# A change to a kernel

A Trainium2 kernel in raw Bass for eight cores. Each change is traced through the code before it is run; then its result is given, and at the end why.

## The inputs

From the reference program:

~~~python
D_MODEL = 1024
BATCH = 4
SEQ = 8192
DEPTH = 1
CHUNK = 64
MIX_WIDTH = D_MODEL
CONV_WIDTH = D_MODEL // 2
CONV_HEADS = 8
CONV_K = 31
GMLP_WIDTH = D_MODEL // 2
GMLP_HEADS = 8
GMLP_HEAD_DIM = GMLP_WIDTH // GMLP_HEADS
GMLP_CHUNK = 2 * CHUNK
IN_WIDTH = 2 * CONV_WIDTH + 2 * GMLP_WIDTH
D_FF = 2816
FFN_CONV_K = 3
NORM_EPS = 1e-6
LN_EPS = 1e-5
kernel_name = "hybrid_conformer_gmlp_convffn_block"
def setup_inputs(seed: int = 0) -> dict:
    key = jax.random.key(seed)
    ks = jax.random.split(key, 24)
    f32 = jnp.float32
    nrm = lambda k, s, scale: jax.random.normal(k, s, f32) * scale
    L = DEPTH
    return {
        "x": jax.random.normal(ks[0], (BATCH, SEQ, D_MODEL), f32),
        "mix_norm_g": 1.0 + nrm(ks[1], (L, D_MODEL), 0.02),
        "w_in": nrm(ks[2], (L, D_MODEL, IN_WIDTH), D_MODEL ** -0.5),
        "b_in": nrm(ks[3], (L, IN_WIDTH), 0.02),
        "conv_a_w": nrm(ks[4], (L, CONV_K, CONV_WIDTH), CONV_K ** -0.5),
        "conv_a_b": nrm(ks[5], (L, CONV_WIDTH), 0.02),
        "ln_a_g": 1.0 + nrm(ks[6], (L, CONV_WIDTH), 0.02),
        "ln_a_b": nrm(ks[7], (L, CONV_WIDTH), 0.02),
        "ln_b_g": 1.0 + nrm(ks[8], (L, GMLP_WIDTH), 0.02),
        "ln_b_b": nrm(ks[9], (L, GMLP_WIDTH), 0.02),
        "w_spatial": nrm(ks[10], (L, GMLP_HEADS, GMLP_CHUNK, GMLP_CHUNK), GMLP_CHUNK ** -0.5),
        "b_spatial": 1.0 + nrm(ks[11], (L, GMLP_HEADS, GMLP_CHUNK), 0.02),
        "w_out": nrm(ks[12], (L, MIX_WIDTH, D_MODEL), MIX_WIDTH ** -0.5),
        "ffn_norm_g": 1.0 + nrm(ks[13], (L, D_MODEL), 0.02),
        "w_up": nrm(ks[14], (L, D_MODEL, 2 * D_FF), D_MODEL ** -0.5),
        "conv_f_w": nrm(ks[15], (L, FFN_CONV_K, 2 * D_FF), FFN_CONV_K ** -0.5),
        "conv_f_b": nrm(ks[16], (L, 2 * D_FF), 0.02),
        "w_down": nrm(ks[17], (L, D_FF, D_MODEL), D_FF ** -0.5),
        "final_norm_g": 1.0 + nrm(ks[18], (D_MODEL,), 0.02),
    }
~~~

## The kernel

This version passes the check below. Parts that the changes do not touch are left out, as marked.

~~~python
import numpy as np
from contextlib import ExitStack
import concourse.bass as bass
import concourse.mybir as mybir
from concourse.bass_utils import run_bass_kernel_spmd
F32 = mybir.dt.float32
BF16 = mybir.dt.bfloat16
AF = mybir.ActivationFunctionType
ALU = mybir.AluOpType
NCORES = 8
D = 1024
SEQ = 8192
TOK = 4096
HALO = 128
TT = 512
NT = TOK // TT
DFF = 2816
NFC = DFF // 128
KD = D // 128
RMS_EPS = 1e-6
LN_EPS = 1e-5
NSLOT = 4
NSET = 3
NX = 3
SLOT_EL = 4608
CONV_K = 31
NPH = 4
NSH = 9
MB = TT // NPH
C_G1, C_G2, C_G3 = 0, 8, 16
C_BIN = 24
C_CB = 36
C_LAG = 40
C_LAB = 44
C_LBG = 48
C_LBB = 52
C_CFW = 56
C_CFB = C_CFW + 132
C_HM = C_CFB + 44
C_EPSR = C_HM + 1
C_EPSL = C_EPSR + 1
NV = C_EPSL + 1
U_OUT, U_UP, U_DN, U_CV, NUNIT = 4, 6, 17, 25, 29
def unit_el(u):
    return 4096 if u < U_DN else 11 * 256 if u < U_CV else 4 * NSH * 128
def unit_of(item):
    s = item[0]
    if s in ("G", "V"):
        return item[2] // 2
    if s == "B":
        return 2
    if s == "U":
        return 3
    if s == "O":
        return U_OUT + item[2] // 4
    if s == "up":
        return U_UP + item[2] // 2
    if s == "dn":
        return U_DN + 2 * item[2] + item[3]
    if s == "C":
        return U_CV + item[2]
    return None
def make_plan(nt):
    p = []
    both = (0, 1)
    p += [("sq1", 0), ("st1", 0), ("r1", 0), ("y1", 0, range(8))]
    p += [("rs", c) for c in range(4)]
    p += [("sq1", 1), ("st1", 1), ("r1", 1), ("y1", 1, range(8))]
    for c in (0, 2):
        for m in both:
            p += [("G", m, c), ("G", m, c + 1), ("sig", m, c), ("sig", m, c + 1)]
            p += [("V", m, c), ("V", m, c + 1), ("glu", m, c), ("glu", m, c + 1)]
    p += [("ainw", 1), ("cw", 0), ("cw", 1)]
    p += [("B", 0, 0), ("vb", 0, 0), ("B", 1, 0), ("vb", 1, 0), ("B", 1, 1), ("vb", 1, 1), ("B", 1, 2), ("vb", 1, 2),
          ("B", 1, 3), ("vb", 1, 3)]
    p += [("ainr", 1)]
    p += [("U", 0, c) for c in range(4)] + [("U", 1, c) for c in range(4)]
    p += [("gel", 0, (0,), range(4)), ("gel", 1, range(4), range(4))]
    p += [("cw", 2), ("bn", 0, 0), ("rstd", 0), ("bn", 1, 0), ("bn", 1, 1), ("bn", 1, 2), ("bn", 1, 3), ("rstd", 1)]
    p += [("cw", 3), ("vln", 0), ("vln", 1)]
    p += [("C", 0, 0), ("C", 1, 0), ("cev", 0, 0), ("cev", 1, 0), ("C", 0, 1), ("C", 1, 1), ("cev", 0, 1), ("cev", 1, 1)]
    p += [("bkw", 1, 0)]
    p += [("C", 0, 2), ("C", 1, 2), ("cev", 0, 2), ("cev", 1, 2), ("C", 0, 3), ("C", 1, 3), ("cev", 0, 3), ("cev", 1, 3)]
    p += [("S", m, c) for m in both for c in range(4)] + [("mb", m, c) for m in both for c in range(4)]
    p += [("bkw", 1, 1), ("bkr", 1, 0), ("bkw", 0, 0), ("bkr", 1, 1), ("bkr", 0, 0)]
    if nt >= 2:
        p += [("x", 2)]
    p += [("ylc", 1, 0), ("ylc", 1, 1), ("ylc", 0, 0), ("ME", 0), ("ME", 1)]
    p += [("lna", 0), ("ra", 0), ("lnb", 0), ("sil", 0), ("lna", 1), ("ra", 1), ("lnb", 1), ("sil", 1)]
    if nt >= 2:
        p += [("sq1", 2)]
    for u in (0, 4):
        for m in both:
            for k in range(u, u + 4):
                p += [("O", m, k), ("xa", m, k)]
    if nt >= 2:
        p += [("st1", 2), ("r1", 2), ("y1", 2, range(8)), ("hcp", 2)]
    p += [("sq2", 0), ("st2", 0), ("r2", 0), ("y2", 0), ("sq2", 1), ("st2", 1), ("r2", 1), ("y2", 1)]
    if nt >= 3:
        p += [("x", 3)]
    for f in range(1, nt + 1):
        m, t = f + 1, f + 2
        mix = m <= nt
        p += [("cor", f)] if f > 1 else []
        for j in range(NFC):
            p += [("up", f, j)]
            if f == 1:
                p += [("bh", f, j)]
            if f > 1:
                if j == 0:
                    p += [("sq3", f - 1, (6, 7))]
                elif j == 1:
                    p += [("st3", f - 1), ("r3", f - 1)]
                elif 2 <= j < 6:
                    p += [("fin", f - 1, 2 * j - 4), ("fin", f - 1, 2 * j - 3)]
                elif j == 7 and t <= nt:
                    p += [("x", t)]
            if mix:
                p += {
                    0: [("G", m, 0), ("G", m, 1), ("sig", m, 0), ("sig", m, 1)],
                    1: [("V", m, 0), ("glu", m, 0)],
                    2: [("V", m, 1), ("glu", m, 1)],
                    3: [("G", m, 2), ("G", m, 3), ("sig", m, 2), ("sig", m, 3)],
                    4: [("V", m, 2), ("glu", m, 2)],
                    5: [("V", m, 3), ("glu", m, 3)],
                    6: [("B", m, 0), ("vb", m, 0), ("ainw", m)],
                    7: [("B", m, 1), ("vb", m, 1)],
                    8: [("ainr", m), ("U", m, 0), ("U", m, 1), ("gel", m, (0, 1), (0, 1))],
                    9: [("B", m, 2), ("vb", m, 2), ("bn", m, 0), ("bn", m, 1)],
                    10: [("B", m, 3), ("vb", m, 3)],
                    11: [("U", m, 2), ("U", m, 3), ("gel", m, (2, 3), (2, 3))],
                    12: [("bn", m, 2), ("bn", m, 3), ("rstd", m), ("C", m, 0)],
                    13: [("vln", m), ("cev", m, 0), ("C", m, 1), ("cev", m, 1)],
                    14: [("S", m, 0), ("S", m, 1), ("mb", m, 0), ("mb", m, 1)],
                    15: [("bkw", m, 0), ("C", m, 2), ("cev", m, 2)],
                    16: [("S", m, 2), ("S", m, 3), ("mb", m, 2), ("mb", m, 3), ("bkr", m, 0)],
                    17: [("C", m, 3), ("cev", m, 3)],
                    18: [("bkw", m, 1), ("ylc", m, 0)],
                    19: [("bkr", m, 1)],
                    20: [("ylc", m, 1)],
                }.get(j, [])
        p += [("sq1", t)] if t <= nt else []
        p += [("dn", f, 0, 0), ("dn", f, 1, 0), ("dn", f, 0, 1), ("xd", f, 0)]
        if mix:
            p += [("ME", m)]
            p += [("st1", t), ("r1", t)] if t <= nt else []
            p += [("lna", m), ("ra", m), ("lnb", m), ("sil", m)]
        p += [("dn", f, 1, 1), ("xd", f, 1)]
        if mix:
            p += [("hcp", t)] if t <= nt else []
            for k in range(KD):
                p += [("O", m, k), ("xa", m, k)]
                p += [("y1", t, (k,))] if t <= nt else []
            p += [("sq2", m)]
        p += [("dn", f, 2, 0)]
        if mix:
            p += [("st2", m), ("r2", m), ("y2", m)]
        p += [("dn", f, 2, 1), ("xd", f, 2), ("sq3", f, range(6)), ("dn", f, 3, 0), ("dn", f, 3, 1), ("xd", f, 3)]
    p += [("sq3", nt, (6, 7)), ("st3", nt), ("r3", nt)] + [("fin", nt, k) for k in range(KD)]
    return p
def unit_uses(plan):
    uses = []
    for it in plan:
        u = unit_of(it)
        if u is not None and (u, max(it[1], 1)) not in uses:
            uses.append((u, max(it[1], 1)))
    return uses
def psum_banks(plan):
    banks, i, n = {}, 0, 8
    for it in plan:
        if it[0] == "up" and n == 8:
            i, n = 0, 4
        if it[0] in ("st1", "st2", "st3", "rs", "G", "V", "B", "U", "S", "C", "O", "ME", "bh"):
            for part in range(2 if it[0] == "ME" else 1):
                banks[it + (part,)] = (8 - n) + i % n
                i += 1
    return banks
def n_v(m, b):
    return b + 1 if m == 0 else 1 + 4 * (m - 1) + b + 1
def n_a(m, c):
    return (4 * (c // 2) + 2 * m + c % 2 if m < 2 else 4 * m + c) + 1
def n_cv(m, c):
    return (2 * c + m if m < 2 else 4 * m + c) + 1
def n_o(m, k):
    return (8 * (k // 4) + 4 * m + k % 4 if m < 2 else 8 * m + k) + 1
def n_pair(f, j):
    return (f - 1) * NFC + j
def build_nc(nt=NT):
    nc = bass.Bass("TRN2", target_bir_lowering=False)
    dt = nc.dram_tensor
    x0_d = dt("x0", [128, KD, HALO], F32, kind="ExternalInput").ap()
    xt_d = dt("xt", [nt, 128, KD, TT], F32, kind="ExternalInput").ap()
    wio_d = dt("wio", [U_UP, 128, 4096], F32, kind="ExternalInput").ap()
    wup_d = dt("wup", [U_DN - U_UP, 128, 4096], F32, kind="ExternalInput").ap()
    wdn_d = dt("wdn", [U_CV - U_DN, 128, 2816], F32, kind="ExternalInput").ap()
    vecs_d = dt("vecs", [128, NV], F32, kind="ExternalInput").ap()
    bv_d = dt("bv", [128, 512], F32, kind="ExternalInput").ap()
    wsT_d = dt("wsT", [128, 8, 128], F32, kind="ExternalInput").ap()
    mask_d = dt("maskT", [128, 128], F32, kind="ExternalInput").ap()
    bs_d = dt("bs", [128, 4, 128], F32, kind="ExternalInput").ap()
    caw_d = dt("caw", [128, 16, NSH, NPH], F32, kind="ExternalInput").ap()
    same_d = dt("same", [128, 32], F32, kind="ExternalInput").ap()
    out_d = dt("out", [nt, 128, KD, TT], F32, kind="ExternalOutput").ap()
    kept_d = [dt(f"kept{u}", [128, unit_el(u)], BF16, kind="Internal").ap() for u in range(NUNIT)]
    abn_d = dt("abn", [NPH, 32, 16, 8 + MB], BF16, kind="Internal").ap()
    cbn_d = dt("cbn", [2, NPH, 128, 2, MB], F32, kind="Internal").ap()
    cbh_d = dt("cbh", [128, NPH, 4], F32, kind="Internal").ap()
    plan = make_plan(nt)
    uses = unit_uses(plan)
    use_no = {key: n for n, key in enumerate(uses)}
    bank_no = psum_banks(plan)
    cast_val, keep_val, load_val = {}, {}, {}
    casts, keeps, loads = [0] * NSLOT, [0] * NSLOT, [0] * NSLOT
    for n, (u, m) in enumerate(uses):
        sl = n % NSLOT
        if m > 1:
            loads[sl] += 16
            load_val[n] = loads[sl]
        else:
            keeps[sl] += 16
            keep_val[n] = keeps[sl]
            if u < U_CV:
                casts[sl] += 16
                cast_val[n] = casts[sl]
    with ExitStack() as es:
        sem = lambda name: es.enter_context(nc.semaphore(name))
        sb = lambda name, shape, dtp: es.enter_context(nc.sbuf_tensor(name, shape, dtp))
        ring = [sb(f"ring{i}", [128, SLOT_EL], BF16) for i in range(NSLOT)]
        xbuf = [sb(f"xb{i}", [128, KD, TT], F32) for i in range(NX)]
        y = sb("y", [128, KD, TT], BF16)
        y1 = sb("y1", [128, KD, TT], BF16)
        mx = sb("mx", [128, KD, TT], BF16)
        sq = sb("sq", [128, KD, TT], BF16)
        a = sb("a", [128, 4, NPH, 8 + MB], BF16)
        aph = sb("aph", [128, 16, 8 + MB], BF16)
        th = [sb(f"th{i}", [128, TT], F32) for i in range(2)]
        cu = sb("cu", [128, 4, TT], F32)
        vt = sb("vt", [128, 4, 512], F32)
        vb = sb("vb", [128, 4, 512], BF16)
        st_r = sb("st_r", [128, TT], F32)
        st_mu = sb("st_mu", [128, TT], F32)
# ... lines 242 to 260 left out
        guh = sb("guh", [128, 4, 4], F32)
        cvh_t = sb("cvh", [128, 4, 4], F32)
        cuh_t = sb("cuh", [128, 4, 4], F32)
        cvh, cuh = (t[:].rearrange("x q c -> x c q") for t in (cvh_t, cuh_t))
        ych = sb("ych", [128, KD, 4], BF16)
        mxh = sb("mxh", [128, KD, 4], BF16)
        bagh = sb("bagh", [128, 1, 2], F32)
        rsbh = sb("rsbh", [128, 1], F32)
        ps = es.enter_context(nc.psum_tensor("ps", [128, 8, 512], F32))
        y1h = g[:, 0:2, :].rearrange("p a (b t) -> p (a b) t", t=128)
        vbh = g[:, 2:3, :]
        caw = acc[0][:].rearrange("p a t -> p (a t)")[:, 0:16 * NSH * NPH].rearrange("p (g d q) -> p g d q", g=16, d=NSH)
        wsT = acc[1][:].rearrange("p a (b t) -> p (a b) t", t=128)
        maskT = acc[2][:, 0, 0:128]
# ... lines 275 to 277 left out
        xl = [[sem(f"xl{i}{h}") for h in range(2)] for i in range(NX)]
        wl = [sem(f"wl{i}") for i in range(NSLOT)]
        wc = [sem(f"wc{i}") for i in range(NSLOT)]
        wk = [sem(f"wk{i}") for i in range(NSLOT)]
        s_ainw, s_ain = sem("s_ainw"), sem("s_ain")
        s_bkw, s_bk = [sem("s_bkw0"), sem("s_bkw1")], [sem("s_bk0"), sem("s_bk1")]
        s_bkhw, s_bkh = sem("s_bkhw"), sem("s_bkh")
        ost = [sem(f"ost{i}") for i in range(4)]
        pe_r1, pe_r2, pe_r3, pe_rs = sem("pe_r1"), sem("pe_r2"), sem("pe_r3"), sem("pe_rs")
# ... lines 287 to 294 left out
        d_on, d_bsb, d_y1, d_yh, d_y2, d_fin = (sem("d_on"), sem("d_bsb"), sem("d_y1"), sem("d_yh"), sem("d_y2"),
                                                sem("d_fin"))
        d_a, d_vt, d_bag, d_vl, d_mb = sem("d_a"), sem("d_vt"), sem("d_bag"), sem("d_vl"), sem("d_mb")
        d_cw, d_cc, d_hc, d_var, d_ln, d_xa = (sem("d_cw"), sem("d_cc"), sem("d_hc"), sem("d_var"), sem("d_ln"),
                                               sem("d_xa"))
        d_cg, d_cv, d_xd, d_own = sem("d_cg"), sem("d_cv"), sem("d_xd"), sem("d_own")
        p_ms, p_rs, p_add, p_g = sem("p_ms"), sem("p_rs"), sem("p_add"), sem("p_g")
        block = es.enter_context(nc.Block())
        vcol = lambda c: vecs[:, c:c + 1]
        slotv = lambda sl: ring[sl][:, 0:4096].rearrange("p (k e) -> p k e", k=KD)
        width1 = lambda m: HALO if m == 0 else TT
        acols = lambda m: slice(HALO - 32, HALO) if m == 0 else slice(0, TT)
        ocols = lambda m: slice(HALO - 4, HALO) if m == 0 else slice(0, TT)
        na = lambda m: 32 if m == 0 else TT
        no = lambda m: 4 if m == 0 else TT
        y1_of = lambda m: y1h if m == 0 else y1
        a_of = lambda m: a[:, :, :, 0:8] if m == 0 else a[:, :, :, 8:8 + MB]
        vt_of = lambda m: vth if m == 0 else vt
        vb_of = lambda m: vbh if m == 0 else vb
        gu_of = lambda m: guh if m == 0 else cu
        cv_of = lambda m: cvh if m == 0 else vt
        cu_of = lambda m: cuh if m == 0 else cu
        yc_of = lambda m: ych if m == 0 else y1
        mx_of = lambda m: mxh if m == 0 else mx
        x_of = lambda m: xbuf[m % NX]
        ffn_bank = lambda n: 2 * (n % 2)
        ffn_no = lambda f, i: 26 * (f - 1) + i
        def unit_done(u, m):
            if u < 2:
                return pe_v, n_a(m, 2 * u + 1)
            if u == 2:
                return pe_b, n_v(m, 3)
            if u == 3:
                return pe_u, 4 * m + 4
            if u < U_UP:
                return pe_o, n_o(m, 4 * (u - U_OUT) + 3)
            if u < U_DN:
                j = 2 * (u - U_UP) + 1
                return (pe_bh, j + 1) if m == 1 else (pe_up, 2 * n_pair(m, j) + 2)
            if u < U_CV:
                s, h = divmod(u - U_DN, 2)
                return (pe_dh, 4 * (m - 1) + s + 1) if h == 0 else (pe_dn, 8 * (m - 1) + 2 * s + 2)
            return pe_c, n_cv(m, u - U_CV)
        def pe(e):
            started = set()
            held = {}
            def weights(it):
                key = (unit_of(it), max(it[1], 1))
                n = use_no[key]
                if key not in started:
                    started.add(key)
                    if n in load_val:
                        e.wait_ge(wl[n % NSLOT], load_val[n])
                    elif n in cast_val:
                        e.wait_ge(wc[n % NSLOT], cast_val[n])
                    else:
                        e.wait_ge(d_cw, key[0] - U_CV + 1)
                return n % NSLOT
            def bank(b, sem_read, value):
                if b in held:
                    e.wait_ge(*held[b])
                held[b] = (sem_read, value)
                return ps[:, b, :]
            for it in plan:
                s, m = it[0], it[1]
                b0 = bank_no.get(it + (0,))
                if s in ("st1", "st2", "st3"):
                    ready, rd, done, n, W, src = {
                        "st1": (a_q1, a_r1, pe_r1, m + 1, width1(m), sq),
                        "st2": (a_q2, a_r2, pe_r2, m + 1, no(m), sq),
                        "st3": (a_q3, a_r3, pe_r3, m, TT, mx)}[s]
                    if s == "st1" and m == 0:
                        e.wait_ge(d_on, 1)
                    e.wait_ge(ready, n)
# ... lines 369 to 380 left out
                elif s in ("G", "V", "U"):
# ... lines 382 to 385 left out
                    W = cols.stop - cols.start
                    rd, done = {"G": (a_th, pe_g), "V": (d_a, pe_v), "U": (a_gu, pe_u)}[s]
                    o = bank(b0, rd, 4 * m + c + 1 if s == "U" else n_a(m, c))
                    for k in range(KD):
                        if s == "G" and c == 0:
                            e.wait_ge(d_y1, 8 * m + k + 1)
                        i = e.matmul(o[:, 0:W], sv[:, k, col:col + 128], y1_of(m)[:, k, cols],
# ... lines 393 to 413 left out
                elif s == "C":
                    ch = it[2]
                    sl = weights(it)
                    if ch == 0:
                        e.wait_ge(s_ain, 16 * max(m, 1))
                    o = bank(b0, d_cc, n_cv(m, ch))
                    for q in range(4):
# ... lines 421 to 428 left out
                elif s == "ME":
                    e.wait_ge(a_yc, 2 * max(m, 1) + 2)
                    for part in range(2):
                        o = bank(bank_no[it + (part,)], d_var, m + 1)
# ... lines 433 to 436 left out
                elif s == "O":
                    k = it[2]
                    sv = slotv(weights(it))
                    if k == 0:
                        e.wait_ge(d_mb, 4 * m + 4)
                    o = bank(b0, d_xa, n_o(m, k))
                    for n, kk in enumerate((4, 5, 6, 7, 0, 1, 2, 3)):
# ... lines 444 to 489 left out
        def act(e):
            own = [0]
            def rsqrt(out, in_, eps, ready):
                own[0] += 1
                e.activation(out=out, in_=in_, func=AF.Ln, bias=vcol(eps), scale=1.0).then_inc(a_own, 1)
                e.wait_ge(a_own, own[0])
                e.activation(out=out, in_=out, func=AF.Exp, scale=-0.5).then_inc(ready, 1)
            def silu(q):
                ag = acc[q % NSET][:, 0, :]
                e.wait_ge(p_add, q + 1)
                e.activation(out=ag, in_=ag, func=AF.Silu).then_inc(a_si, 1)
            for it in plan:
# ... lines 502 to 541 left out
                elif s == "ylc":
# ... lines 543 to 545 left out
                    else:
                        e.wait_ge(s_bk[h], 16 * m)
                    if h == 0:
                        e.wait_ge(pe_u, 4 * m + 4)
# ... lines 550 to 569 left out
                elif s == "sq2":
                    if m == 0:
                        e.wait_ge(pe_r1, min(nt, 2) + 1)
                    elif m == 1 or m == nt:
                        e.wait_ge(pe_r2, m)
# ... lines 575 to 580 left out
                elif s == "r2":
                    if m == 0:
                        e.wait_ge(d_y1, 8 * min(nt, 2) + 8)
                    elif m == 1:
                        e.wait_ge(d_yh, 1)
# ... lines 586 to 625 left out
                elif s == "r3":
                    if m < nt:
                        e.wait_ge(d_y2, 8 * (m + 1))
                    elif nt > 1:
                        e.wait_ge(d_fin, 8 * (nt - 1))
                    e.wait_ge(pe_r3, m)
                    rsqrt(st_r[:], ps[:, bank_no[("st3", m, 0)], :], C_EPSR, a_r3)
        def dve(e):
            own = [0]
            def mine(i):
                own[0] += 1
                i.then_inc(d_own, 1)
            def own_done():
                e.wait_ge(d_own, own[0])
            def corrections(f, j0, j1):
                cur = uh[f % 2][:, j0:j1, :, :]
                cor = corr[:, j0:j1, :, :]
                tmp = ctmp[:, j0:j1, :]
                w0v = vecs[:, C_CFW:C_CFW + 44].rearrange("p (v j) -> p j v", v=2)[:, j0:j1, :]
                w1v = vecs[:, C_CFW + 44:C_CFW + 88].rearrange("p (v j) -> p j v", v=2)[:, j0:j1, :]
                mine(e.tensor_tensor(out=cor[:, :, :, 0], in0=cur[:, :, :, 0], in1=w0v, op=ALU.mult))
                mine(e.tensor_tensor(out=tmp, in0=cur[:, :, :, 1], in1=w1v, op=ALU.mult))
                mine(e.tensor_tensor(out=cor[:, :, :, 1], in0=cur[:, :, :, 1], in1=w0v, op=ALU.mult))
                own_done()
                mine(e.tensor_tensor(out=cor[:, :, :, 0], in0=cor[:, :, :, 0], in1=tmp, op=ALU.add))
                own_done()
            mine(e.memset(onesm[:], 1.0 / D))
            e.memset(ones5[:], 1.0 / 512).then_inc(d_on, 1)
            for it in plan:
# ... lines 655 to 685 left out
                    i = e.scalar_tensor_tensor(out=ac, in0=pm(ps[:, bank_no[("V", m, c, 0)], 0:na(m)]),
                                               scalar=vcol(C_BIN + c), in1=pm(th[c % 2][:, 0:na(m)]),
                                               op0=ALU.add, op1=ALU.mult)
# ... lines 689 to 693 left out
                elif s == "vb":
                    b = it[2]
                    e.wait_ge(pe_b, n_v(m, b))
                    if m >= 2 and b == 0:
                        e.wait_ge(s_bkw[0], 64 * (m - 1))
                        e.wait_ge(s_bkw[1], 64 * (m - 1))
                    if m == 0:
                        e.wait_ge(cst2, 96)
                    e.tensor_tensor(out=vt_of(m)[:, b, :], in0=ps[:, bank_no[("B", m, b, 0)], :], in1=bv[:],
                                    op=ALU.add).then_inc(d_vt, 1)
# ... lines 704 to 719 left out
                elif s == "mb":
# ... lines 721 to 734 left out
                    e.tensor_tensor(out=mx_of(m)[:, 4 + c, :], in0=tmp, in1=gu_of(m)[:, c, :],
                                    op=ALU.mult).then_inc(d_mb, 1)
                elif s == "cw":
                    ch = it[1]
                    n = use_no[(U_CV + ch, 1)]
                    sl = n % NSLOT
                    e.wait_ge(cst2, 96)
                    e.wait_ge(*unit_done(*uses[n - NSLOT]))
                    e.wait_ge(wk[sl], keep_val[n - NSLOT])
                    for q in range(4):
                        w = ring[sl][:, q * NSH * 128:(q + 1) * NSH * 128].rearrange("x (d p c) -> x d p c", d=NSH, p=NPH)
# ... lines 746 to 749 left out
                elif s == "cev":
                    ch = it[2]
                    e.wait_ge(pe_c, n_cv(m, ch))
                    if ch == 0:
                        e.wait_ge(d_vl, m + 1)
                    e.tensor_copy(out=cv_of(m)[:, ch, :],
                                  in_=ps[:, bank_no[("C", m, ch, 0)], 0:no(m)]).then_inc(d_cc, 1)
                elif s == "hcp":
                    e.wait_ge(s_ainw, 64 * (m - 1))
                    e.tensor_copy(out=a[:, :, :, 0:8], in_=a[:, :, :, MB:MB + 8]).then_inc(d_hc, 1)
                elif s == "lna":
                    W = no(m)
                    e.wait_ge(pe_me, m + 1)
                    mine(e.tensor_copy(out=st_mu[:, 0:W], in_=ps[:, bank_no[("ME", m, 0)], 0:W]))
# ... lines 764 to 766 left out
                    e.tensor_tensor(out=st_t[:, 0:W], in0=ps[:, bank_no[("ME", m, 1)], 0:W], in1=st_t[:, 0:W],
                                    op=ALU.subtract).then_inc(d_var, 1)
                elif s == "lnb":
                    W = no(m)
                    if m == 0:
                        e.wait_ge(s_bkh, 16)
                    else:
                        for h in range(2):
                            e.wait_ge(s_bk[h], 16 * m)
                    for c in range(4):
                        mine(e.scalar_tensor_tensor(out=cu_of(m)[:, c, :], in0=cu_of(m)[:, c, :], scalar=vcol(C_CB + c),
# ... lines 778 to 789 left out
                elif s == "y2":
                    e.wait_ge(a_r2, m + 1)
                    if m == 0:
# ... lines 793 to 796 left out
                        own_done()
                        e.tensor_scalar(out=yh[:], in0=yh[:], scalar1=vcol(C_HM), scalar2=None,
                                        op0=ALU.mult).then_inc(d_yh, 1)
                    else:
# ... lines 801 to 806 left out
                elif s == "up":
                    j = it[2]
                    q = n_pair(m, j)
                    bb = ffn_bank(ffn_no(m, j))
                    acg = acc[q % NSET]
                    tap = lambda t, v: vcol(C_CFW + 44 * t + v * NFC + j)
                    if m == 1:
                        e.wait_ge(a_uh, j + 1)
# ... lines 815 to 821 left out
                    e.tensor_tensor(out=acg[:, :, 0:2], in0=acg[:, :, 0:2], in1=corr[:, j, :, :],
                                    op=ALU.add).then_inc(d_cg, 1)
                    if m < nt:
                        mine(e.tensor_copy(out=uh[(m + 1) % 2][:, j, :, :], in_=ps[:, bb:bb + 2, TT - 2:TT]))
                    own_done()
# ... lines 827 to 829 left out
                elif s == "xd":
                    sw = it[2]
                    for i in range(2):
                        k = 2 * sw + i
                        e.wait_ge(pe_dn, 8 * (m - 1) + k + 1)
                        xk = x_of(m)[:, k, :]
                        e.tensor_tensor(out=xk, in0=xk, in1=ps[:, ffn_bank(ffn_no(m, NFC + sw)) + i, :],
                                        op=ALU.add).then_inc(d_xd, 1)
                elif s == "fin":
# ... lines 839 to 843 left out
        def pool(e):
            def gate(q, j):
                acg = acc[q % NSET]
                e.wait_ge(a_si, q + 1)
                e.wait_ge(d_cv, q + 1)
                e.tensor_tensor(out=g[:, j, :], in0=acg[:, 0, :], in1=acg[:, 1, :], op=ALU.mult).then_inc(p_g, 1)
            cast = [0]
            def casts(upto):
                while cast[0] < min(upto + 1, len(uses)):
                    n = cast[0]
                    cast[0] += 1
                    if n not in cast_val:
                        continue
                    u, sl = uses[n][0], n % NSLOT
                    if n >= NSLOT:
                        e.wait_ge(*unit_done(*uses[n - NSLOT]))
                        if n - NSLOT in keep_val:
                            e.wait_ge(wk[sl], keep_val[n - NSLOT])
                    src = wio_d[u] if u < U_UP else wup_d[u - U_UP] if u < U_DN else wdn_d[u - U_DN]
                    e.dma_start(out=ring[sl][:, 0:unit_el(u)], in_=src).then_inc(wc[sl], 16)
            casts(NSLOT - 1)
            e.memset(half[:], -0.5).then_inc(p_ms, 1)
            for it in plan:
                s, m = it[0], it[1]
                u = unit_of(it)
                if u is not None:
                    casts(use_no[(u, max(m, 1))] + NSLOT - 1)
                if s == "rstd":
                    nb = 1 if m == 0 else 4
                    bg, rs = (bagh, rsbh) if m == 0 else (bag, rsb)
                    e.wait_ge(d_bag, n_v(m, nb - 1))
                    if m == 0:
                        e.wait_ge(p_ms, 1)
                    var = bg[:, :, 1]
                    e.tensor_scalar(out=var, in0=var, scalar1=LN_EPS, scalar2=1.0, op0=ALU.add,
                                    op1=ALU.mult).then_inc(p_ms, 1)
                    e.wait_ge(p_ms, m + 2)
                    e.tensor_tensor(out=rs[:], in0=var, in1=half[:, 0:nb], op=ALU.pow).then_inc(p_rs, 1)
                elif s == "up":
                    j = it[2]
                    q = n_pair(m, j)
                    ag = acc[q % NSET][:, 0, :]
                    e.wait_ge(d_cg, q + 1)
                    e.tensor_tensor(out=ag[:, 1:TT], in0=ag[:, 1:TT], in1=bbuf[q % 2][:, 0:TT - 1],
                                    op=ALU.add).then_inc(p_add, 1)
                    if j > 0:
                        gate(q - 1, j - 1)
                    if j == NFC - 1:
                        gate(q, j)
        def sp(e):
            nk, nl = [0], [0]
            def keep(upto):
                while nk[0] < min(upto + 1, len(uses)):
                    n = nk[0]
                    nk[0] += 1
                    if n not in keep_val:
                        continue
                    u, sl = uses[n][0], n % NSLOT
                    if n in cast_val:
                        e.wait_ge(wc[sl], cast_val[n])
                    else:
                        e.wait_ge(d_cw, u - U_CV + 1)
                    e.dma_start(out=kept_d[u], in_=ring[sl][:, 0:unit_el(u)]).then_inc(wk[sl], 16)
            def load(upto):
                while nl[0] < min(upto + 1, len(uses)):
                    n = nl[0]
                    nl[0] += 1
                    if n not in load_val:
                        continue
                    (u, m), sl = uses[n], n % NSLOT
                    if m == 2:
                        first = use_no[(u, 1)]
                        e.wait_ge(wk[first % NSLOT], keep_val[first])
                    e.wait_ge(*unit_done(*uses[n - NSLOT]))
                    if n - NSLOT in keep_val:
                        e.wait_ge(wk[sl], keep_val[n - NSLOT])
                    e.dma_start(out=ring[sl][:, 0:unit_el(u)], in_=kept_d[u]).then_inc(wl[sl], 16)
            def load_x(m):
                W = HALO if m == 0 else TT
                src = x0_d if m == 0 else xt_d[m - 1]
                for h in range(2):
                    if m == 3:
                        e.wait_ge(d_yh, 1)
                    elif m > 3:
                        for i in (2 * h, 2 * h + 1):
                            e.wait_ge(ost[i], 16 * (m - 3))
                    e.dma_start(out=x_of(m)[:, 4 * h:4 * h + 4, 0:W],
                                in_=src[:, 4 * h:4 * h + 4, :]).then_inc(xl[m % NX][h], 16)
            load_x(0)
            load_x(1)
            e.dma_start(out=vecs[:], in_=vecs_d).then_inc(cst, 16)
            for o, i in ((caw, caw_d), (same, same_d), (wsT, wsT_d), (maskT, mask_d), (bsb[:], bs_d), (bv[:], bv_d)):
                e.dma_start(out=o, in_=i).then_inc(cst2, 16)
            for it in plan:
                s, m = it[0], it[1]
                u = unit_of(it)
                if u is not None:
                    n = use_no[(u, max(m, 1))]
                    keep(n + 1)
                    load(n + NSLOT - 1)
                if s == "x":
                    load_x(m)
                elif s == "ainw":
                    e.wait_ge(d_a, n_a(m, 3))
                    if m >= 2:
                        e.wait_ge(s_ain, 16 * (m - 1))
                    for q in range(4):
                        e.dma_start(out=abn_d.rearrange("p c (h q) m -> q c h p m", q=4)[q],
                                    in_=a[32 * q:32 * q + 32, :, :, :]).then_inc(s_ainw, 16)
                elif s == "ainr":
                    e.wait_ge(s_ainw, 64 * m)
                    if m >= 2:
                        e.wait_ge(pe_c, 4 * m)
                    e.dma_start(out=aph[:], in_=abn_d.rearrange("p c g m -> (p c) g m")).then_inc(s_ain, 16)
                elif s == "bkw":
                    h = it[2]
                    if m == 0:
                        e.wait_ge(d_cc, n_cv(0, 3))
                        for p in range(NPH):
                            e.dma_start(out=cbh_d.rearrange("(q c) p h -> p c q h", q=4)[p],
                                        in_=cvh_t[32 * p:32 * p + 32, :, :]).then_inc(s_bkhw, 16)
                        continue
                    e.wait_ge(d_cc, n_cv(m, 2 * h + 1))
                    if m >= 2:
                        e.wait_ge(s_bk[h], 16 * (m - 1))
                    for p in range(NPH):
                        e.dma_start(out=cbn_d[h, p].rearrange("(q c) h m -> c h q m", q=4),
                                    in_=vt[32 * p:32 * p + 32, 2 * h:2 * h + 2, :].rearrange(
                                        "c h (q m) -> c h q m", q=4)).then_inc(s_bkw[h], 16)
                elif s == "bkr":
                    h = it[2]
                    if m == 0:
                        e.wait_ge(s_bkhw, 64)
                        e.dma_start(out=cuh_t[:], in_=cbh_d).then_inc(s_bkh, 16)
                        continue
                    e.wait_ge(s_bkw[h], 64 * m)
                    e.wait_ge(d_mb, 4 * m + 2 * h + 2)
                    e.dma_start(out=cu[:, 2 * h:2 * h + 2, :].rearrange("x h (p m) -> x h p m", p=NPH),
                                in_=cbn_d[h].rearrange("p x h m -> x h p m")).then_inc(s_bk[h], 16)
                elif s == "fin":
                    k = it[2]
                    if k % 2:
                        e.wait_ge(d_fin, 8 * (m - 1) + k + 1)
                        e.dma_start(out=out_d[m - 1][:, k - 1:k + 1, :],
                                    in_=x_of(m)[:, k - 1:k + 1, :]).then_inc(ost[k // 2], 16)
            for i in range(4):
                e.wait_ge(ost[i], 16 * nt)
        block.tensor(pe)
        block.scalar(act)
        block.vector(dve)
        block.gpsimd(pool)
        block.sync(sp)
    return nc
def _host_inputs(x, mix_norm_g, w_in, b_in, conv_a_w, conv_a_b, ln_a_g, ln_a_b, ln_b_g, ln_b_b,
                 w_spatial, b_spatial, w_out, ffn_norm_g, w_up, conv_f_w, conv_f_b, w_down, final_norm_g):
    f = lambda v: np.asarray(v, dtype=np.float32)
    x = f(x)
    col = lambda v, n: f(v).reshape(n, 128).T
    vecs = np.zeros((128, NV), np.float32)
    vecs[:, C_G1:C_G1 + 8] = col(mix_norm_g[0], 8)
    vecs[:, C_G2:C_G2 + 8] = col(ffn_norm_g[0], 8)
    vecs[:, C_G3:C_G3 + 8] = col(final_norm_g, 8)
    vecs[:, C_BIN:C_BIN + 12] = col(f(b_in[0])[:1536], 12)
    vecs[:, C_CB:C_CB + 4] = col(conv_a_b[0], 4)
# ... lines 1008 to 1017 left out
    w = f(conv_a_w[0])
    caw = np.zeros((NPH, 32, 16, NSH, NPH), np.float32)
    for p in range(NPH):
        for d in range(NSH):
            for q in range(NPH):
                tap = NPH * (d - NSH + 1) + p - q + CONV_K - 1
                if 0 <= tap < CONV_K:
                    caw[p, :, :, d, q] = w[tap].reshape(16, 32).T
    wi, wo, wu, wdn = f(w_in[0]), f(w_out[0]), f(w_up[0]), f(w_down[0])
    def unit(mat, starts):
        cols = np.concatenate([np.arange(s, s + 128) for s in starts])
        return mat[:, cols].reshape(-1, 128, len(cols)).transpose(1, 0, 2).reshape(128, -1)
    wio = np.stack([unit(wi, (512, 640, 0, 128)), unit(wi, (768, 896, 256, 384)),
                    unit(wi, (1536, 1664, 1792, 1920)), unit(wi, (1024, 1152, 1280, 1408)),
# ... lines 1032 to 1034 left out
    common = {
        "wio": wio, "wup": wup, "wdn": wdn,
        "bv": np.ascontiguousarray(np.broadcast_to(f(b_in[0])[None, 1536:2048], (128, 512))),
        "wsT": np.ascontiguousarray(f(w_spatial[0]).transpose(2, 0, 1)),
        "maskT": np.triu(np.ones((128, 128), np.float32)),
        "bs": np.ascontiguousarray(np.repeat(f(b_spatial[0]), 64, axis=0).reshape(4, 128, 128).transpose(1, 0, 2)),
        "caw": np.ascontiguousarray(caw.reshape(128, 16, NSH, NPH)),
        "same": np.tile(np.eye(32, dtype=np.float32), (NPH, 1)),
    }
    in_maps = []
    for c in range(NCORES):
        b, half = divmod(c, 2)
        t0 = half * TOK
        rows = lambda t: t.T.reshape(KD, 128, -1).transpose(1, 0, 2)
        x0 = np.zeros((128, KD, HALO), np.float32)
        v = vecs.copy()
# ... lines 1051 to 1056 left out
        m["vecs"] = v
        in_maps.append(m)
    return in_maps
def kernel(**inputs):
    in_maps = _host_inputs(**inputs)
    nc = build_nc()
    res = run_bass_kernel_spmd(nc, in_maps, core_ids=list(range(NCORES)))
    out = np.empty((4, SEQ, D), np.float32)
    for c in range(NCORES):
        b, half = divmod(c, 2)
        out[b, half * TOK:(half + 1) * TOK, :] = res.results[c]["out"].transpose(0, 3, 2, 1).reshape(TOK, D)
    return out
~~~

## The check

Each version is built for the chip and then run in the instruction-level simulator with its race detector on. The run must end, and the outputs must be finite and agree with the reference within bounds. A version can fail by a data race, a semaphore race, a deadlock, NaN or inf, wrong values, a read of memory that it has not written, or a refusal by the build. The simulator fills memory that was never written with NaN and refuses most reads of bytes that still belong to an earlier tile. The race detector takes semaphore waits and drains, with what follows from them, as order. Queue order serves between TensorE's matmuls and transposes, except in the row-tile case below; on another engine it does not order a compute instruction's write after an earlier compute instruction's read, whatever the distance. It also counts as data races, when nothing orders them, two engines on one PSUM bank and 32-partition quadrant, reads included; two matmuls from different row tiles of one tiling mode into one bank and quadrant; and two Pool instructions in which different Q7 cores both read or both write the same 16 partitions, the cores being counted from each operand's start partition. A wait on an engine's compute instruction covers its earlier compute instructions. Most reads of SBUF or PSUM bytes last written under another tensor's name are refused, padding included.

## Change 1, to the kernel above

~~~diff
--- before.py
+++ after.py
@@ -118,33 +118,29 @@
             if mix:
                 p += {
                     0: [("G", m, 0), ("G", m, 1), ("sig", m, 0), ("sig", m, 1)],
-                    1: [("V", m, 0), ("glu", m, 0)],
-                    2: [("V", m, 1), ("glu", m, 1)],
-                    3: [("G", m, 2), ("G", m, 3), ("sig", m, 2), ("sig", m, 3)],
-                    4: [("V", m, 2), ("glu", m, 2)],
-                    5: [("V", m, 3), ("glu", m, 3)],
-                    6: [("B", m, 0), ("vb", m, 0), ("ainw", m)],
-                    7: [("B", m, 1), ("vb", m, 1)],
-                    8: [("ainr", m), ("U", m, 0), ("U", m, 1), ("gel", m, (0, 1), (0, 1))],
-                    9: [("B", m, 2), ("vb", m, 2), ("bn", m, 0), ("bn", m, 1)],
-                    10: [("B", m, 3), ("vb", m, 3)],
-                    11: [("U", m, 2), ("U", m, 3), ("gel", m, (2, 3), (2, 3))],
-                    12: [("bn", m, 2), ("bn", m, 3), ("rstd", m), ("C", m, 0)],
-                    13: [("vln", m), ("cev", m, 0), ("C", m, 1), ("cev", m, 1)],
-                    14: [("S", m, 0), ("S", m, 1), ("mb", m, 0), ("mb", m, 1)],
-                    15: [("bkw", m, 0), ("C", m, 2), ("cev", m, 2)],
-                    16: [("S", m, 2), ("S", m, 3), ("mb", m, 2), ("mb", m, 3), ("bkr", m, 0)],
-                    17: [("C", m, 3), ("cev", m, 3)],
-                    18: [("bkw", m, 1), ("ylc", m, 0)],
-                    19: [("bkr", m, 1)],
-                    20: [("ylc", m, 1)],
+                    1: [("V", m, 0), ("glu", m, 0), ("V", m, 1), ("glu", m, 1)],
+                    2: [("G", m, 2), ("G", m, 3), ("sig", m, 2), ("sig", m, 3)],
+                    3: [("V", m, 2), ("glu", m, 2), ("V", m, 3), ("glu", m, 3)],
+                    4: [("B", m, 0), ("vb", m, 0), ("B", m, 1), ("vb", m, 1)],
+                    5: [("ainw", m), ("B", m, 2), ("vb", m, 2), ("B", m, 3), ("vb", m, 3)],
+                    6: [("U", m, 0), ("U", m, 1), ("gel", m, (0, 1), (0, 1))],
+                    7: [("ainr", m), ("U", m, 2), ("U", m, 3), ("gel", m, (2, 3), (2, 3)), ("bn", m, 0), ("bn", m, 1)],
+                    8: [("bn", m, 2), ("bn", m, 3), ("rstd", m), ("C", m, 0)],
+                    9: [("vln", m), ("cev", m, 0), ("C", m, 1), ("cev", m, 1)],
+                    10: [("S", m, 0), ("S", m, 1), ("mb", m, 0), ("mb", m, 1)],
+                    11: [("bkw", m, 0), ("C", m, 2), ("cev", m, 2)],
+                    12: [("bkr", m, 0), ("S", m, 2), ("S", m, 3), ("mb", m, 2), ("mb", m, 3)],
+                    13: [("C", m, 3), ("cev", m, 3)],
+                    14: [("bkw", m, 1), ("ylc", m, 0)],
+                    15: [("bkr", m, 1)],
+                    17: [("ylc", m, 1)],
+                    18: [("ME", m), ("lna", m), ("ra", m)],
+                    19: [("lnb", m)],
+                    20: [("sil", m)],
                 }.get(j, [])
         p += [("sq1", t)] if t <= nt else []
         p += [("dn", f, 0, 0), ("dn", f, 1, 0), ("dn", f, 0, 1), ("xd", f, 0)]
-        if mix:
-            p += [("ME", m)]
-            p += [("st1", t), ("r1", t)] if t <= nt else []
-            p += [("lna", m), ("ra", m), ("lnb", m), ("sil", m)]
+        p += [("st1", t), ("r1", t)] if t <= nt else []
         p += [("dn", f, 1, 1), ("xd", f, 1)]
         if mix:
             p += [("hcp", t)] if t <= nt else []
@@ -158,6 +154,19 @@
         p += [("dn", f, 2, 1), ("xd", f, 2), ("sq3", f, range(6)), ("dn", f, 3, 0), ("dn", f, 3, 1), ("xd", f, 3)]
     p += [("sq3", nt, (6, 7)), ("st3", nt), ("r3", nt)] + [("fin", nt, k) for k in range(KD)]
     return p
+def uses_freed(plan, uses):
+    last = {}
+    for i, it in enumerate(plan):
+        if unit_of(it) is not None:
+            last[uses.index((unit_of(it), max(it[1], 1)))] = i
+        if it[0] == "bh":
+            last[uses.index((U_UP + it[2] // 2, 1))] = i
+    freed, n = [], NSLOT - 1
+    for i in range(len(plan)):
+        while n + 1 < len(uses) and last[n + 1 - NSLOT] <= i:
+            n += 1
+        freed.append(n)
+    return freed
 def unit_uses(plan):
     uses = []
     for it in plan:
@@ -169,7 +178,7 @@
     banks, i, n = {}, 0, 8
     for it in plan:
         if it[0] == "up" and n == 8:
-            i, n = 0, 4
+            i, n = 0, 2
         if it[0] in ("st1", "st2", "st3", "rs", "G", "V", "B", "U", "S", "C", "O", "ME", "bh"):
             for part in range(2 if it[0] == "ME" else 1):
                 banks[it + (part,)] = (8 - n) + i % n
@@ -208,6 +217,7 @@
     plan = make_plan(nt)
     uses = unit_uses(plan)
     use_no = {key: n for n, key in enumerate(uses)}
+    freed = uses_freed(plan, uses)
     bank_no = psum_banks(plan)
     cast_val, keep_val, load_val = {}, {}, {}
     casts, keeps, loads = [0] * NSLOT, [0] * NSLOT, [0] * NSLOT
@@ -317,7 +327,7 @@
         yc_of = lambda m: ych if m == 0 else y1
         mx_of = lambda m: mxh if m == 0 else mx
         x_of = lambda m: xbuf[m % NX]
-        ffn_bank = lambda n: 2 * (n % 2)
+        ffn_bank = lambda n: 2 * (n % 3)
         ffn_no = lambda f, i: 26 * (f - 1) + i
         def unit_done(u, m):
             if u < 2:
@@ -863,11 +873,8 @@
                     e.dma_start(out=ring[sl][:, 0:unit_el(u)], in_=src).then_inc(wc[sl], 16)
             casts(NSLOT - 1)
             e.memset(half[:], -0.5).then_inc(p_ms, 1)
-            for it in plan:
+            for it, free in zip(plan, freed):
                 s, m = it[0], it[1]
-                u = unit_of(it)
-                if u is not None:
-                    casts(use_no[(u, max(m, 1))] + NSLOT - 1)
                 if s == "rstd":
                     nb = 1 if m == 0 else 4
                     bg, rs = (bagh, rsbh) if m == 0 else (bag, rsb)
@@ -890,6 +897,7 @@
                         gate(q - 1, j - 1)
                     if j == NFC - 1:
                         gate(q, j)
+                casts(free)
         def sp(e):
             nk, nl = [0], [0]
             def keep(upto):
@@ -934,13 +942,11 @@
             e.dma_start(out=vecs[:], in_=vecs_d).then_inc(cst, 16)
             for o, i in ((caw, caw_d), (same, same_d), (wsT, wsT_d), (maskT, mask_d), (bsb[:], bs_d), (bv[:], bv_d)):
                 e.dma_start(out=o, in_=i).then_inc(cst2, 16)
-            for it in plan:
+            for it, free in zip(plan, freed):
                 s, m = it[0], it[1]
                 u = unit_of(it)
                 if u is not None:
-                    n = use_no[(u, max(m, 1))]
-                    keep(n + 1)
-                    load(n + NSLOT - 1)
+                    keep(use_no[(u, max(m, 1))] + 1)
                 if s == "x":
                     load_x(m)
                 elif s == "ainw":
@@ -957,35 +963,34 @@
                     e.dma_start(out=aph[:], in_=abn_d.rearrange("p c g m -> (p c) g m")).then_inc(s_ain, 16)
                 elif s == "bkw":
                     h = it[2]
-                    if m == 0:
-                        e.wait_ge(d_cc, n_cv(0, 3))
-                        for p in range(NPH):
-                            e.dma_start(out=cbh_d.rearrange("(q c) p h -> p c q h", q=4)[p],
-                                        in_=cvh_t[32 * p:32 * p + 32, :, :]).then_inc(s_bkhw, 16)
-                        continue
-                    e.wait_ge(d_cc, n_cv(m, 2 * h + 1))
+                    e.wait_ge(d_cc, n_cv(m, 3 if m == 0 else 2 * h + 1))
                     if m >= 2:
                         e.wait_ge(s_bk[h], 16 * (m - 1))
                     for p in range(NPH):
-                        e.dma_start(out=cbn_d[h, p].rearrange("(q c) h m -> c h q m", q=4),
-                                    in_=vt[32 * p:32 * p + 32, 2 * h:2 * h + 2, :].rearrange(
-                                        "c h (q m) -> c h q m", q=4)).then_inc(s_bkw[h], 16)
+                        if m == 0:
+                            e.dma_start(out=cbh_d.rearrange("(q c) p h -> p c q h", q=4)[p],
+                                        in_=cvh_t[32 * p:32 * p + 32, :, :]).then_inc(s_bkhw, 16)
+                        else:
+                            e.dma_start(out=cbn_d[h, p].rearrange("(q c) h m -> c h q m", q=4),
+                                        in_=vt[32 * p:32 * p + 32, 2 * h:2 * h + 2, :].rearrange(
+                                            "c h (q m) -> c h q m", q=4)).then_inc(s_bkw[h], 16)
                 elif s == "bkr":
                     h = it[2]
                     if m == 0:
                         e.wait_ge(s_bkhw, 64)
                         e.dma_start(out=cuh_t[:], in_=cbh_d).then_inc(s_bkh, 16)
-                        continue
-                    e.wait_ge(s_bkw[h], 64 * m)
-                    e.wait_ge(d_mb, 4 * m + 2 * h + 2)
-                    e.dma_start(out=cu[:, 2 * h:2 * h + 2, :].rearrange("x h (p m) -> x h p m", p=NPH),
-                                in_=cbn_d[h].rearrange("p x h m -> x h p m")).then_inc(s_bk[h], 16)
+                    else:
+                        e.wait_ge(s_bkw[h], 64 * m)
+                        e.wait_ge(d_mb, 4 * m + 2 * h + 2)
+                        e.dma_start(out=cu[:, 2 * h:2 * h + 2, :].rearrange("x h (p m) -> x h p m", p=NPH),
+                                    in_=cbn_d[h].rearrange("p x h m -> x h p m")).then_inc(s_bk[h], 16)
                 elif s == "fin":
                     k = it[2]
                     if k % 2:
                         e.wait_ge(d_fin, 8 * (m - 1) + k + 1)
                         e.dma_start(out=out_d[m - 1][:, k - 1:k + 1, :],
                                     in_=x_of(m)[:, k - 1:k + 1, :]).then_inc(ost[k // 2], 16)
+                load(free)
             for i in range(4):
                 e.wait_ge(ost[i], 16 * nt)
         block.tensor(pe)
~~~

### Trace

1. The diff in order.
 - `make_plan`: mixer items move to earlier `j`; `ME`/`lna`/`ra` go to j=18, `lnb` to 19, `sil` to 20; `st1`/`r1` stay after the first `xd`.
 - `uses_freed`: new; for each plan index, the last weight use whose ring slot is free.
 - `psum_banks`: non-FFN items get 2 rotating banks (6, 7) once the FFN starts.
 - `ffn_bank`: three pairs, banks 0-5.
 - pool: `casts(free)` after each item; sp: `keep` before, `load(free)` after.
 - `bkw`/`bkr`: `continue` becomes if/else, so that `load(free)` is reached.

2. Bank arithmetic. `ffn_no` is 26*(f-1)+i with i from 0 to 25: 22 pairs plus four `dn` sweeps. The numbers run on without a gap, so n%3 cycles cleanly across tiles: n=25 takes pair 1, n=26 pair 2. The readers use the same function: `bb = ffn_bank(ffn_no(m, j))` and `xd` with `NFC + sw`. Largest bank is 4+1=5; the others use `(8 - n) + i % n`, that is 6 or 7. The sets are disjoint during FFN.

3. Does the FFN's first write of banks 4 and 5 race with a reader from the opening phase? `bank()` keeps `held[b]` per physical bank and waits before each reuse, whoever held it. The PE code of `up` and `dn` lies in lines left out; their wait is not visible. A wait made through `bank` adapts by itself, and a wait on the release of use n-2 would also cover n-3. The printed mechanism covers it; this one point stays unseen.

4. Two rotating banks: can PE wait for ever? Tile f>1: `G0`→one bank, `G1`→the other, `st3` waits for `sig0`, `V0` for `sig1`, `V1` for `r3`. `sig0` and `sig1` are ahead of `r3` on ACT, and `r3` waits `d_y2, 8*(m+1)`, from `y2` of tile f, issued before this FFN loop. At j=18 `ME` takes both banks; the earlier holders were read by items ahead of it in the plan. `O` alternates with `xa`. In each pair the reader precedes the reuse in plan order, so no cycle forms.

5. Does an early `ME` find its data? PE waits `a_yc, 2 * max(m, 1) + 2`; for m=2 that is 6, reached by `ylc(2,1)` at j=17. It needs `s_bk[1]`>=32, from `bkr(2,1)` at j=15, which needs `d_mb`>=12 (`mb` 3 at j=12) and `s_bkw[1]`>=128 (j=14). All lie earlier on their queues.

6. Buffer lifetimes under the new order. `ylc` writes `y1`, the tile's own input; with h=0 it waits `pe_u, 4*m+4`, and `U` now ends at j=7, after `B` at j=5 and `V` at j=3 on PE. A wait on that matmul covers the earlier ones. `y1(t)` later overwrites it on DVE after `lna`, which waited `pe_me`. `cev(m,0)` writes `vt` after `d_vl, m+1`. `bkr` writes `cu[:, 2h:2h+2]` after `d_mb, 4m+2h+2`; at j=12, h=0 needs only `mb` 0 and 1 from j=10. `gel` follows `U`, which follows the previous tile's `O` on PE.

7. Could `st_r` be lost with `r1(t)` now after `ra`? Before, `r1(t)` came ahead of `ra`, `lnb` and `sil`, with `y1(t)` after them, so `ra` could not use the same row without destroying `y1`'s scale. The new order removes that overlap. `ra`'s body is left out in act. The printed `lna` leaves the variance in `st_t`, separate from `st_r`.

8. `sil` fills the convolution half of `mx` sooner. The earlier reader is `st3(f-1)` at j=1 on PE, ahead of `ME`; `sil` follows `lnb`, then `ra`, then `d_var`, then `pe_me`. That chain orders the overwrite.

9. `aph` and `a`: `ainw` (j=5) waits `d_a, n_a(m,3)`, the last `glu` being at j=3. `ainr` (j=7) waits `s_ainw, 64*m` and `pe_c, 4*m`, the previous tile's 4 `C` items. `C` 0 at j=8 waits `s_ain, 16*m`. `hcp` still waits `64*(t-1)`.

10. `uses_freed` by hand. Uses: u0-u3 are 0-3, C0-C3 are 4-7, u4, u5, u6 are 8-10, u0(2) is 11, u7 12, u1(2) 13, u8 14, u2(2) 15, u9 16, u3(2) 17, u10 18, C0(2) 19, C1(2) 20, u11 21, C2(2) 22, u12 23, C3(2) 24, u13 25. Use 11 frees when `C(1,3)` (use 7) is last; `unit_done` is `pe_c` 8, and n_cv(1,3)=2*3+1+1=8. Use 14 needs use 10, whose last item is `bh(1,1)`: the `bh` clause matches `(pe_bh, j + 1)`. Use 21 needs use 17, last at `U(2,3)`, j=7, with `pe_u`>=12.

11. Does each use start after its slot was freed? C0(2), use 19, starts at j=8 and replaces use 15, done at j=5. C3(2), use 24 at j=13, replaces C1(2), done at j=9. `dn(1,0,0)`, use 29, replaces u13, done at j=15. Each precedes the first need.

12. Can `keep(n+1)` block sp on a cast that pool issues only after a later item? Use 12 is kept at `G(2,0)`, its predecessor use 8 ending in the opening `O`. Use 14 at j=2, freed at j=1. Use 16 at j=4, freed at j=3. Use 18 at j=6, freed at j=5. Use 21 at j=9, freed at j=7. Use 25 at j=13, freed at j=11. Use 35 at `O(2,4)`, freed by `dn(1,0,1)`. Use 36 at `dn(1,2,0)`, freed by `dn(1,1,1)`. None points forward.

13. Can pool stall ACT by waiting in `casts(free)`? After `U(2,3)` pool waits for `pe_u` 12, which needs `gel` of `U` 0 and 1. ACT reaches it after `up(1,7)`; pool had issued `p_add` 8 in that item before the cast. Every wait refers to an item at or before the present index.

14. Slot writes: a load or cast waits `unit_done(*uses[n - NSLOT])` and `wk`, as before the move; each second-tile load also waits for its first `keep`. The `bkw` merge for m=0 keeps `d_cc, n_cv(0,3)`, skips the m>=2 wait and raises `s_bkhw` to 64. `bkr` is likewise equal.

15. Weighing: the riskiest new access is the FFN matmul write into banks 4 and 5, closed by `e.wait_ge(*held[b])` provided the unseen `up` code goes through `bank`. The second risk, a cycle through the blocking `load(free)`, closes because `last[n + 1 - NSLOT] <= i`. No fault was found in the printed lines; a pass is forecast.

Verdict before the run: it passes the check (chance of passing: 82 in 100).

### Result

The version passed the check. It also gave the right result on a Trainium2 chip.

## Why change 1 passed

A near version deadlocked:

~~~text
DeadlockException: Deadlock detected!
simulate(): machine quiescent with 5 timeline(s) still parked — deadlock:
  Core 0: ACT waits for PL, PL waits for PE, PE waits for ACT.
  Core 0: ACT is stuck at I-9736 (EventSemaphore, just before kernel.py:500): p_add (Sem187) is 8 and must be >= 9. PL I-15337 (TensorTensor, kernel.py:887) would add 1, but comes 3 instructions after I-15334, where PL is stuck; 167 more instructions would add to it.
[cut]
~~~

From that version to this one (the hunks that bear on the fault; 4 others are left out):

~~~diff
--- before.py
+++ after.py
@@ -119,31 +119,27 @@
                 p += {
                     0: [("G", m, 0), ("G", m, 1), ("sig", m, 0), ("sig", m, 1)],
-                    1: [("V", m, 0), ("glu", m, 0)],
-                    2: [("V", m, 1), ("glu", m, 1)],
-                    3: [("G", m, 2), ("G", m, 3), ("sig", m, 2), ("sig", m, 3)],
-                    4: [("V", m, 2), ("glu", m, 2)],
-                    5: [("V", m, 3), ("glu", m, 3)],
-                    6: [("B", m, 0), ("vb", m, 0), ("ainw", m)],
-                    7: [("B", m, 1), ("vb", m, 1)],
-                    8: [("ainr", m), ("U", m, 0), ("U", m, 1), ("gel", m, (0, 1), (0, 1))],
-                    9: [("B", m, 2), ("vb", m, 2), ("bn", m, 0), ("bn", m, 1)],
-                    10: [("B", m, 3), ("vb", m, 3)],
-                    11: [("U", m, 2), ("U", m, 3), ("gel", m, (2, 3), (2, 3))],
-                    12: [("bn", m, 2), ("bn", m, 3), ("rstd", m), ("C", m, 0)],
-                    13: [("vln", m), ("cev", m, 0), ("C", m, 1), ("cev", m, 1)],
-                    14: [("S", m, 0), ("S", m, 1), ("mb", m, 0), ("mb", m, 1)],
-                    15: [("bkw", m, 0), ("C", m, 2), ("cev", m, 2)],
-                    16: [("S", m, 2), ("S", m, 3), ("mb", m, 2), ("mb", m, 3), ("bkr", m, 0)],
-                    17: [("C", m, 3), ("cev", m, 3)],
-                    18: [("bkw", m, 1), ("ylc", m, 0)],
-                    19: [("bkr", m, 1)],
-                    20: [("ylc", m, 1)],
+                    1: [("V", m, 0), ("glu", m, 0), ("V", m, 1), ("glu", m, 1)],
+                    2: [("G", m, 2), ("G", m, 3), ("sig", m, 2), ("sig", m, 3)],
+                    3: [("V", m, 2), ("glu", m, 2), ("V", m, 3), ("glu", m, 3)],
+                    4: [("B", m, 0), ("vb", m, 0), ("B", m, 1), ("vb", m, 1)],
+                    5: [("ainw", m), ("B", m, 2), ("vb", m, 2), ("B", m, 3), ("vb", m, 3)],
+                    6: [("U", m, 0), ("U", m, 1), ("gel", m, (0, 1), (0, 1))],
+                    7: [("ainr", m), ("U", m, 2), ("U", m, 3), ("gel", m, (2, 3), (2, 3)), ("bn", m, 0), ("bn", m, 1)],
+                    8: [("bn", m, 2), ("bn", m, 3), ("rstd", m), ("C", m, 0)],
+                    9: [("vln", m), ("cev", m, 0), ("C", m, 1), ("cev", m, 1)],
+                    10: [("S", m, 0), ("S", m, 1), ("mb", m, 0), ("mb", m, 1)],
+                    11: [("bkw", m, 0), ("C", m, 2), ("cev", m, 2)],
+                    12: [("bkr", m, 0), ("S", m, 2), ("S", m, 3), ("mb", m, 2), ("mb", m, 3)],
+                    13: [("C", m, 3), ("cev", m, 3)],
+                    14: [("bkw", m, 1), ("ylc", m, 0)],
+                    15: [("bkr", m, 1)],
+                    17: [("ylc", m, 1)],
+                    18: [("ME", m), ("lna", m), ("ra", m)],
+                    19: [("lnb", m)],
+                    20: [("sil", m)],
                 }.get(j, [])
         p += [("sq1", t)] if t <= nt else []
         p += [("dn", f, 0, 0), ("dn", f, 1, 0), ("dn", f, 0, 1), ("xd", f, 0)]
-        if mix:
-            p += [("ME", m)]
-            p += [("st1", t), ("r1", t)] if t <= nt else []
-            p += [("lna", m), ("ra", m), ("lnb", m), ("sil", m)]
+        p += [("st1", t), ("r1", t)] if t <= nt else []
         p += [("dn", f, 1, 1), ("xd", f, 1)]
         if mix:
@@ -159,4 +155,17 @@
     p += [("sq3", nt, (6, 7)), ("st3", nt), ("r3", nt)] + [("fin", nt, k) for k in range(KD)]
     return p
+def uses_freed(plan, uses):
+    last = {}
+    for i, it in enumerate(plan):
+        if unit_of(it) is not None:
+            last[uses.index((unit_of(it), max(it[1], 1)))] = i
+        if it[0] == "bh":
+            last[uses.index((U_UP + it[2] // 2, 1))] = i
+    freed, n = [], NSLOT - 1
+    for i in range(len(plan)):
+        while n + 1 < len(uses) and last[n + 1 - NSLOT] <= i:
+            n += 1
+        freed.append(n)
+    return freed
 def unit_uses(plan):
     uses = []
@@ -209,4 +218,5 @@
     uses = unit_uses(plan)
     use_no = {key: n for n, key in enumerate(uses)}
+    freed = uses_freed(plan, uses)
     bank_no = psum_banks(plan)
     cast_val, keep_val, load_val = {}, {}, {}
@@ -864,9 +874,6 @@
             casts(NSLOT - 1)
             e.memset(half[:], -0.5).then_inc(p_ms, 1)
-            for it in plan:
+            for it, free in zip(plan, freed):
                 s, m = it[0], it[1]
-                u = unit_of(it)
-                if u is not None:
-                    casts(use_no[(u, max(m, 1))] + NSLOT - 1)
                 if s == "rstd":
                     nb = 1 if m == 0 else 4
@@ -891,4 +898,5 @@
                     if j == NFC - 1:
                         gate(q, j)
+                casts(free)
         def sp(e):
             nk, nl = [0], [0]
~~~

The easiest place to break is Pool's refill wait. It sits in the queue that also produces `p_add`. Here `casts(free)` follows each item, and `last[n + 1 - NSLOT] <= i` lets Pool wait only for slots whose last use is at or before that item.

The near version already had two rotating banks and `2 * (n % 3)`, but called `casts(use_no[...] + NSLOT - 1)` before the item. By its plan, `up(1,8)` is use 17, so Pool must first cast use 20, the unit replacing use 16, `B` of tile 2. `unit_done` asks `pe_b` for 9, that is `B(2,3)`, planned at j=10. The add that takes `p_add` from 8 to 9 stands behind that wait: I-15337, three instructions after I-15334. ACT waits for it.

PE likely stops at `bh(1,10)`: with two banks, `bh(1,10)` returns to the bank of `bh(1,9)`, whose ACT read likely follows the blocked `silu`. The four banks of the earlier kernel hold `bh(1,9)` to `B(2,3)` apart, which protected the same Pool line.

The rule comes from the code and message: a queue must not wait for later work that depends on its own pending increment.

The trace in hindsight. The forecast was right. Steps 10 to 13 decided it: they recount the uses and show that no refill or keep wait points forward. Step 13 is false in one detail: `gel` of `U` 0 and 1 stands at j=6, so ACT reaches it before `up(1,7)`, not after. The step also leaves out that `U(2,3)` takes the bank last held by `bh(1,7)`. Both readers stand ahead of that `U` in the plan, so its conclusion holds. Step 4's bank argument covers only tile f>1, leaving out the `bh` items of f=1, where the near version stuck. There too the reader preceded the reuse in plan order, so that order alone does not exclude a cycle; steps 10 and 13 close that case on the Pool side. Step 3 rested on the left-out `up` code of PE, step 5 on the left-out increments of `a_yc`, and step 7 on the left-out `ra`. The run settles those doubts for this version.

To carry over. When rotating PSUM banks are cut in a kernel whose Pool queue prefetches weights, recompute which plan item frees each awaited ring slot, and check that it does not lie beyond an increment still queued behind that wait.
